# A change to a kernel

A Trainium2 kernel in Tile. Each change is traced through the code before it is run; then its result is given, and at the end why.

## The inputs

From the reference program:

~~~python
D_MODEL = 1024
BATCH = 1
SEQ = 512
DEPTH = 2
D_BRANCH = 512
M_HEADS = 4
M_HEAD_DIM = D_BRANCH // M_HEADS
M_CHUNK = 64
M_CONV = 4
R_BLOCKS = 8
R_BLOCK_DIM = D_BRANCH // R_BLOCKS
R_CONV = 4
R_C = 8.0
A_HEADS = 8
A_HEAD_DIM = D_BRANCH // A_HEADS
IDX_HEADS = 8
IDX_DIM = 64
TOPK_MAX = 256
Q_BLOCK = 128
ROPE_THETA = 10000.0
D_FF = 3 * D_MODEL
FFN_CONV = 3
EPS = 1e-6
IN_SPLITS = (
    2 * D_BRANCH,
    D_BRANCH,
    D_BRANCH,
    M_HEADS,
    M_HEADS,
    D_BRANCH,
    D_BRANCH,
    D_BRANCH,
    D_BRANCH,
    D_BRANCH,
    IDX_HEADS * IDX_DIM,
    IDX_DIM,
    IDX_HEADS,
    3 * D_MODEL,
)
N_IN = sum(IN_SPLITS)
kernel_name = 'hybrid_mlstm_rglru_dsa_trunk'
~~~

The reference program's inputs, by name, type and shape:

~~~text
x: float32 [1, 512, 1024]
positions: int32 [1, 512]
norm_mix: float32 [2, 1024]
w_in: float32 [2, 1024, 8272]
mlstm_conv_w: float32 [2, 4, 1024]
mlstm_conv_b: float32 [2, 1024]
mlstm_i_bias: float32 [2, 4]
mlstm_f_bias: float32 [2, 4]
mlstm_norm: float32 [2, 512]
rglru_conv_w: float32 [2, 4, 512]
rglru_conv_b: float32 [2, 512]
rglru_w_a: float32 [2, 8, 64, 64]
rglru_b_a: float32 [2, 512]
rglru_w_x: float32 [2, 8, 64, 64]
rglru_b_x: float32 [2, 512]
rglru_lambda: float32 [2, 512]
w_branch: float32 [2, 3, 512, 1024]
w_out: float32 [2, 1024, 1024]
norm_ffn: float32 [2, 1024]
ffn_up: float32 [2, 1024, 6144]
ffn_conv_w: float32 [2, 3, 3072]
ffn_conv_b: float32 [2, 3072]
ffn_down: float32 [2, 3072, 1024]
norm_final: float32 [1024]
~~~

## The kernel

This version passes the check below. Parts that the changes do not touch are left out, as marked.

~~~python
from contextlib import ExitStack, nullcontext
from types import SimpleNamespace
import numpy as np
import concourse.bass as bass
import concourse.tile as tile
from concourse import mybir
from concourse._compat import with_exitstack
F32 = mybir.dt.float32
FR = mybir.dt.float32r
BF = mybir.dt.bfloat16
I32 = mybir.dt.int32
AF = mybir.ActivationFunctionType
ALU = mybir.AluOpType
PSUM = bass.MemoryType.PSUM
P = 128
S = 512
D = 1024
NT = S // P
KD = D // P
DFF = 3072
NH = DFF // P
HC = 8
EPS = 1e-6
NEG = -1.0e30
GONE = -3.0e38
OFF = dict(qk=0, v=1024, o=1536, i=2048, f=2052, rx=2056, rg=2568, aq=3080, ak=3592, av=4104,
           qi=4616, ki=5128, w=5192, ga=5200, gb=6224, gc=7248)
C_MW, C_MB, C_RW, C_RB, C_BA, C_BX, C_LAM, C_FW, C_FB, C_IB, C_FBI, C_MN = 0, 32, 40, 56, 60, 64, 68, 72, 144, 168, 169, 170
NCH = 174
K_ID, K_MQ, K_MS, K_INV = 0, 128, 256, 384
NK = 385
SECTIONS = ("mv", "sm", "rx", "qk", "qi", "q", "k", "av", "mo")
@with_exitstack
def tile_trunk(ctx, tc, x, pos, wts, chan, rgw, const, norm_mix, norm_ffn, norm_final, out, depth=2, dbg=None):
    nc = tc.nc
    V, A, T, G = nc.vector, nc.scalar, nc.tensor, nc.gpsimd
    def pool(name, bufs, **kw):
        return ctx.enter_context(tc.tile_pool(name=name, bufs=bufs, **kw))
    one = pool("one", 1)
    wp = pool("wp", 3)
    rawp = pool("rawp", 2)
    slot = pool("slot", 1)
    m1p = pool("m1", 3)
    two = pool("two", 2)
    sml = pool("sml", 2)
    dram = pool("dram", 1, space=bass.MemoryType.DRAM)
    psA = pool("psA", 4, space=PSUM)
    psS = pool("psS", 2, space=PSUM)
    psT = pool("psT", 1, space=PSUM)
    psO = pool("psO", 1, space=PSUM)
    def accA():
        return psA.tile([P, 512], F32, tag="A", name="A")
    def accS():
        return psS.tile([P, 512], F32, tag="s", name="s")
    def accT():
        return psT.tile([P, 512], F32, tag="t", name="t")
    def accO():
        return psO.tile([P, 512], F32, tag="o", name="o")
    def S1(tag, shape=(P, 4, 512), dt=F32):
        return slot.tile(list(shape), dt, tag=tag, name=tag)
    def m1(dt=F32):
        return m1p.tile([P, 512], dt, tag="m1", name="m1")
    def tw(tag, shape=(P, 512), dt=F32):
        return two.tile(list(shape), dt, tag=tag, name=tag)
    xh = one.tile([P, KD, S], FR, name="xh")
    xl = one.tile([P, KD, S], FR, name="xl")
    kst = one.tile([P, NK], F32, name="kst")
    cosT = one.tile([P, S], F32, name="cosT")
    sinT = one.tile([P, S], F32, name="sinT")
    half = one.tile([P, 4], F32, name="half")
    res = {}
    def new_x():
        res["x"] = [S1(g, (P, 2, D)) for g in ("S11", "S12")]
    def X(t, cs=slice(0, D)):
        return res["x"][t // 2][:, t % 2, cs]
    new_x()
    nc.sync.dma_start(out=X(0), in_=x[0:P, :])
    ident = kst[:, K_ID:K_ID + P]
    V.memset(half, -0.5)
    warm = sml.tile([P, 1], F32, tag="rs", name="warm")
    A.activation(out=warm, in_=half[:, 0:1], func=AF.Square)
    wz = S1("S9", (P, 512), BF)
    V.memset(wz, 0.0)
    for _ in range(18):
        T.matmul(accS(), lhsT=wz[:, 0:P], rhs=wz, start=True, stop=True)
    nu = wts.shape[0]
    st = dict(dma=0, spl=0, use=0, slot=0)
    raws, spl, alt = {}, {}, {}
    def dma_to(n):
        while st["dma"] < min(n, nu):
            u = st["dma"]
            r = rawp.tile([P, 1024], F32, tag="raw", name="raw")
            nc.sync.dma_start(out=r, in_=wts[u])
            raws[u] = r
            st["dma"] += 1
    def split_to(n):
        while st["spl"] < min(n, nu):
            u = st["spl"]
            dma_to(u + 1)
            r = raws.pop(u)
            if u in alt:
                both = slot.tile([P, 2, 1024], FR, tag=alt.pop(u), name="wx")
                h, l = both[:, 0, :], both[:, 1, :]
            else:
                h = wp.tile([P, 1024], FR, tag="wh", name="wh")
                l = wp.tile([P, 1024], FR, tag="wl", name="wl")
            with tc.high_priority():
                A.activation(out=h, in_=r, func=AF.Copy)
                V.tensor_tensor(out=l, in0=r, in1=h.bitcast(F32), op=ALU.subtract)
            spl[u] = (h, l)
            st["spl"] += 1
    def unit(ahead=3):
        u = st["use"]
        st["use"] += 1
        split_to(u + ahead)
        dma_to(st["spl"] + 2)
        return spl.pop(u)
    def hl_split(ps, h, l):
        a = A.activation(out=h, in_=ps, func=AF.Copy)
        v = V.tensor_tensor(out=l, in0=ps, in1=h.bitcast(F32), op=ALU.subtract)
        return a, v
    def after(ins):
        return tc.issue_after(getattr(ins, "ins", ins))
    streams = []
    def pump():
        st["slot"] += 1
        for g in list(streams):
            if g[1]:
                with tc.high_priority():
                    r = next(g[0], None)
            else:
                r = next(g[0], None)
            if r is None:
                streams.remove(g)
    def run(g, high=True):
        streams.append((g, high))
    def drain():
        while streams:
            pump()
    def steps(fns, wait=0):
        for _ in range(wait):
            yield 1
        for f in fns:
            f()
            yield 1
    def f_mm(ps, w, b_h, b_l, nk):
        wh, wl = w
        n = 3 * nk
        i = 0
        for k in range(nk):
            for a, b in ((wl, b_h), (wh, b_l)):
                T.matmul(ps, lhsT=a[:, k, :], rhs=b[:, k, :], start=(i == 0), stop=False)
                i += 1
                if i == 12 and n > 12:
                    pump()
        for k in range(nk):
            i += 1
            T.matmul(ps, lhsT=wh[:, k, :], rhs=b_h[:, k, :], start=False, stop=(i == n))
        pump()
    def f_group():
        h, l = unit()
        ps = accA()
        f_mm(ps, (h.rearrange("p (k c) -> p k c", c=P), l.rearrange("p (k c) -> p k c", c=P)), xh, xl, KD)
        return ps
    def f_halves(mid):
        ws = [[w.rearrange("p (k c) -> p k c", c=P) for w in unit()] for _ in range(2)]
        ps = [accA(), accA()]
        for n in range(2):
            ts = slice(n * 256, (n + 1) * 256)
            for i, (w, p) in enumerate(zip(ws, ps)):
                f_mm(p[:, ts], w, xh[:, :, ts], xl[:, :, ts], KD)
                if n == 0:
                    mid[i]()
        return ps
    def t_block(ps, a_h, a_l, ws, t, start, stop):
        i, n, tt = 0, 6 * len(ws), slice(t * P, (t + 1) * P)
        for k0, h, l in ws:
            for j in range(2):
                for a, b in ((a_h, l), (a_l, h), (a_h, h)):
                    i += 1
                    T.matmul(ps, lhsT=a[k0 + j][:, tt], rhs=b[:, j, :], start=(start and i == 1), stop=(stop and i == n))
                    if i == 12 and n > 12:
                        pump()
    def t_units(k0, n, ahead):
        ws = []
        for u in range(n):
            h, l = unit(ahead)
            ws.append((k0 + 2 * u, h.rearrange("p (k c) -> p k c", c=512), l.rearrange("p (k c) -> p k c", c=512)))
        return ws
    def t_section(a_h, a_l, evac, hook=None, spare=()):
        ps = []
        alt.update({st["use"] + 5 + i: tag for i, tag in enumerate(spare)})
        for half_ in range(2):
            ws = t_units(4 * half_, 2, 3)
            for t in range(NT):
                if half_ == 0:
                    ps.append(accA())
                t_block(ps[t], a_h, a_l, ws, t, half_ == 0, half_ == 1)
                if half_ == 1:
                    evac(t, ps[t])
                elif hook and t in hook:
                    hook[t]()
                pump()
                if half_ and spare and t < 2:
                    split_to(st["use"] + 3 + t)
                    dma_to(st["spl"] + 2)
    def t_whole(a_h, a_l, evac, hook=None):
        ws = t_units(0, 4, 1)
        turned = {}
        for t in range(NT):
            ps = accA()
            with after(turned[t - 2]) if t - 2 in turned else nullcontext():
                t_block(ps, a_h, a_l, ws, t, True, True)
            a, v = evac(t, ps)
            if hook:
                turned[t] = hook(t)
            pump()
            with after(a), after(v):
                split_to(st["use"] + t if 0 < t < 3 else 0)
    XH = [xh[:, k, :] for k in range(KD)]
    XL = [xl[:, k, :] for k in range(KD)]
    class Norm:
        def __init__(self, row, tags, first=False):
            self.tags, self.xn, self.first = tags, {}, first
            self.g = slot.tile([P, D], F32, tag="S8", name="grow")
            (nc.sync if first else nc.scalar).dma_start(out=self.g, in_=row.partition_broadcast(P))
        def rows(self, t, sink=None):
            with tc.high_priority():
                xn = slot.tile([P, D], F32, tag=self.tags[t % len(self.tags)], name="xn")
                ss = sml.tile([P, 2], F32, tag="ss", name="ss")
                rs = sml.tile([P, 1], F32, tag="rs", name="rs")
                lo, hi = slice(0, 512), slice(512, D)
                if self.first and t == 0:
                    V.tensor_tensor_reduce(out=xn[:, lo], in0=X(t, lo), in1=X(t, lo), scale=1.0, scalar=0.0,
                                           op0=ALU.mult, op1=ALU.add, accum_out=ss[:, 0:1])
                else:
                    A.activation(out=xn[:, hi], in_=X(t, lo), func=AF.Square, accum_out=ss[:, 0:1])
                V.tensor_tensor(out=xn[:, lo], in0=X(t, lo), in1=self.g[:, lo], op=ALU.mult)
# ... lines 239 to 241 left out
                G.tensor_tensor(out=rs, in0=rs, in1=half[:, 0:1], op=ALU.pow)
                a = A.activation(out=xn[:, lo], in_=xn[:, lo], func=AF.Copy, scale=rs)
                v = V.scalar_tensor_tensor(out=xn[:, hi], in0=X(t, hi), scalar=rs, in1=self.g[:, hi],
                                       op0=ALU.mult, op1=ALU.mult)
                if sink:
                    for cs in (lo, hi):
                        sink(t, cs, xn[:, cs])
            self.xn[t] = xn
            return a, v
        def turn(self, t):
            def f():
                xn = self.xn.pop(t)
                with tc.high_priority():
                    for n in range(2):
                        ps = accS()
                        for c in range(4):
                            k = 4 * n + c
                            ins = T.transpose(ps[:, c * P:(c + 1) * P], xn[:, k * P:(k + 1) * P], ident)
                        self.last = hl_split(ps.rearrange("p (c t) -> p c t", c=4), xh[:, 4 * n:4 * n + 4, t * P:(t + 1) * P],
                                             xl[:, 4 * n:4 * n + 4, t * P:(t + 1) * P])
                return ins
            return f
    def to_F(src, t, H, L):
        ps = accT()
        for c in range(4):
            T.transpose(ps[:, c * P:(c + 1) * P], src[:, c * P:(c + 1) * P], ident)
        p3 = ps.rearrange("p (c t) -> p c t", c=4)
        hl_split(p3, H[:, :, t * P:(t + 1) * P], L[:, :, t * P:(t + 1) * P])
    def rope_tables():
        pi_ = m1(I32)
        nc.scalar.dma_start(out=pi_, in_=pos.partition_broadcast(P))
        ang = tw("th")
        V.tensor_copy(out=ang, in_=pi_)
        V.tensor_scalar(out=ang, in0=ang, scalar1=kst[:, K_INV:K_INV + 1], scalar2=None, op0=ALU.mult)
        tau = 2.0 * np.pi
        parts, rest = [], tau
        for bits in (8, 8, 8):
            e = np.floor(np.log2(rest)) - (bits - 1)
            v = float(np.floor(rest / 2.0 ** e) * 2.0 ** e)
            parts.append(v)
            rest -= v
        parts.append(float(np.float32(rest)))
        magic = 1.5 * 2.0 ** 23
        for sc in (4096.0, 1.0):
            n = tw("g1")
            V.tensor_scalar(out=n, in0=ang, scalar1=float(np.float32(1.0 / (tau * sc))), scalar2=magic,
                            op0=ALU.mult, op1=ALU.add)
            V.tensor_scalar(out=n, in0=n, scalar1=-magic, scalar2=None, op0=ALU.add)
            for v in parts:
                V.scalar_tensor_tensor(out=ang, in0=n, scalar=-v * sc, in1=ang, op0=ALU.mult, op1=ALU.add)
        lim = 3.1415925
        V.tensor_scalar(out=ang, in0=ang, scalar1=lim, scalar2=-lim, op0=ALU.min, op1=ALU.max)
        A.activation(out=sinT, in_=ang, func=AF.Sin)
        V.scalar_tensor_tensor(out=ang, in0=ang, scalar=-1.0, in1=ang, op0=ALU.mult, op1=ALU.min)
        V.tensor_scalar(out=ang, in0=ang, scalar1=float(np.float32(np.pi / 2)), scalar2=None, op0=ALU.add)
        A.activation(out=cosT, in_=ang, func=AF.Sin)
        res["cs"] = dram.tile([2, P, S], F32, name="cs")
        for n, tab in enumerate((cosT, sinT)):
            G.dma_start(out=res["cs"][n], in_=tab)
    def conv(ps, ch, cw, cb, ntap, step):
        acc = m1()
        with tc.high_priority():
            A.activation(out=acc, in_=ps, func=AF.Identity, scale=ch[:, cw + (ntap - 1) * step:cw + (ntap - 1) * step + 1],
                         bias=ch[:, cb:cb + 1])
            for d in range(1, ntap):
                j = ntap - 1 - d
                V.scalar_tensor_tensor(out=acc[:, d:], in0=ps[:, :S - d], scalar=ch[:, cw + j * step:cw + j * step + 1],
                                       in1=acc[:, d:], op0=ALU.mult, op1=ALU.add)
        return acc
    def softplus(sp, lam):
        u, w_, q1 = sp[:, 0, :], sp[:, 1, :], sp[:, 2, :]
        V.scalar_tensor_tensor(out=u, in0=lam, scalar=-1.0, in1=lam, op0=ALU.mult, op1=ALU.max)
        A.activation(out=u, in_=u, func=AF.Exp, scale=-1.0)
        V.tensor_scalar(out=w_, in0=u, scalar1=1.0, scalar2=None, op0=ALU.add)
        V.scalar_tensor_tensor(out=u, in0=w_, scalar=-1.0, in1=u, op0=ALU.add, op1=ALU.subtract)
        V.reciprocal(out=q1, in_=w_)
        V.tensor_tensor(out=u, in0=u, in1=q1, op=ALU.mult)
        A.activation(out=w_, in_=w_, func=AF.Ln)
        V.tensor_tensor(out=w_, in0=w_, in1=u, op=ALU.subtract)
    def rope_pair(place):
        for g in range(2):
            pa = f_group()
            pb = f_group()
            dh, dl = [dram.tile([2, 32, 4, S], F32, tag=n, name=n, bufs=2) for n in ("dh", "dl")]
            for half_, (u, v, op) in enumerate(((pa, pb, ALU.subtract), (pb, pa, ALU.add))):
                a, b = m1(), tw("th", dt=FR)
                b32 = b.bitcast(F32)
                with tc.high_priority():
                    V.tensor_tensor(out=a, in0=u, in1=cosT, op=ALU.mult)
                    V.tensor_tensor(out=b32, in0=v, in1=sinT, op=ALU.mult)
# ... lines 332 to 339 left out
    for l in range(depth):
# ... lines 341 to 354 left out
        ch = two.tile([P, NCH], F32, tag="ch", name="ch")
        nc.scalar.dma_start(out=ch, in_=chan[l])
        e = SimpleNamespace()
        F_ = slice(96, 100)
        R_ = slice(64, 68)
        def sec_mv():
            e.mv = S1("S3", (P, NT, 4, 129))
            V.memset(e.mv[:, :, :, 128:129], 1.0)
            def ev(t, ps):
                with tc.high_priority():
                    A.activation(out=e.mv[:, t, :, 0:128], in_=ps.rearrange("p (h d) -> p h d", h=4), func=AF.Copy)
            t_section(XH, XL, ev, mv_post)
        def sec_sm():
# ... lines 368 to 371 left out
            e.ki = one.tile([P, 2, S], FR, tag="ki", name="ki")
            cs = S1("S10", (P, 3, S))
            kf = cs[:, 2, :]
            smF = one.tile([P, S], F32, tag="wk", name="smF")
# ... lines 376 to 381 left out
            def k_turn():
                a, b = m1(), m1()
                for o0, o1, op in ((0, 32, ALU.subtract), (32, 0, ALU.add)):
                    V.tensor_tensor(out=a[o0:o0 + 32], in0=kf[o0:o0 + 32], in1=cs[o0:o0 + 32, 0, :], op=ALU.mult)
                    V.tensor_tensor(out=b[o0:o0 + 32], in0=kf[o1:o1 + 32], in1=cs[o1:o1 + 32, 1, :], op=ALU.mult)
                    V.tensor_tensor(out=a[o0:o0 + 32], in0=a[o0:o0 + 32], in1=b[o0:o0 + 32], op=op)
                hl_split(a[0:64], e.ki[0:64, 0, :], e.ki[0:64, 1, :])
                G.dma_start(out=e.ki[64:128].bitcast(F32), in_=e.ki[0:64].bitcast(F32))
# ... lines 390 to 417 left out
            e.gd = dram.tile([4, S], F32, name="gd")
# ... lines 419 to 421 left out
            def w_turn():
                pw = accT()
                for t in range(NT):
                    T.transpose(pw[:, 32 * t:32 * t + 32], smF[64:96, t * P:(t + 1) * P], kst[64:96, K_ID + 64:K_ID + 96])
                e.wT = one.tile([P, NT, 8], F32, tag="wT", name="wT")
                V.tensor_scalar(out=e.wT, in0=pw[:, 0:128].rearrange("p (t c) -> p t c", c=32)[:, :, 4:12],
                                scalar1=float(np.float32(8.0 ** -0.5)), scalar2=0.125, op0=ALU.mult, op1=ALU.mult)
            def b_turn():
                pw = accT()
                for j in range(10):
                    T.transpose(pw[:, 4 * j:4 * j + 4], e.Br[R_, j * P:(j + 1) * P], kst[R_, K_ID + 64:K_ID + 68])
                for j in range(4):
                    T.transpose(pw[:, 40 + 4 * j:44 + 4 * j], mm[R_, j * P:(j + 1) * P], kst[R_, K_ID + 64:K_ID + 68])
                e.BT = one.tile([P, 14, 4], F32, tag="BT", name="BT")
                V.tensor_copy(out=e.BT, in_=pw[:, 0:56].rearrange("p (b h) -> p b h", h=4))
            run(steps([w_turn, b_turn, k_turn], 8))
        def sec_qi():
            e.qi = [S1("S4", dt=FR), S1("S5", dt=FR)]
            def place(g, dh, dl):
                t = e.qi[g]
                return (t[0:64], dh), (t[64:128], dl)
            rope_pair(place)
        def sec_q():
            e.q = [S1("S7", dt=FR), S1("S11", dt=FR)]
            def place_q(g, dh, dl):
                t = e.q[g]
                return (t[0:64], dh), (t[64:128], dl)
            def place_k(g, dh, dl):
                if not e.k:
                    while not e.mixed:
                        pump()
                    e.k = [S1("S12", dt=FR), S1("S1", dt=FR)]
                    e.kl = [S1("S2", dt=FR), S1("S10", dt=FR)]
                return [(t[r], d) for t, d in ((e.k[g], dh), (e.kl[g], dl)) for r in (slice(0, 64), slice(64, 128))]
            rope_pair(place_q)
            rope_pair(place_k)
        def sec_av():
            e.av = S1("S6")
            def ev(t, ps):
                with tc.high_priority():
                    A.activation(out=e.av[:, t, :], in_=ps, func=AF.Copy)
            t_section(XH, XL, ev)
        def sec_mo():
            e.yaH, e.yaL = S1("S4", dt=FR), S1("S5", dt=FR)
            mn = sml.tile([P, 4], F32, tag="mn", name="mn")
# ... lines 467 to 482 left out
        def g_scores():
            for t in (1, 2, 3):
                W = (t + 1) * P
# ... lines 486 to 505 left out
        def g_topk():
            for _ in range(3):
# ... lines 508 to 510 left out
                W = (t + 1) * P
                wk = one.tile([P, S], F32, tag="wk", name="wk")
                src = sc
                for i in range(16):
                    m8 = sml.tile([P, 8], F32, tag="m8", name="m8")
# ... lines 516 to 524 left out
                bt = one.tile([P, W], BF, tag=f"bias{t}", name="bias")
# ... lines 526 to 530 left out
        def sec_qk():
            e.qkF = [S1("S1"), S1("S2")]
            for c in range(8):
                ps = f_group()
                acc = conv(ps, ch, C_MW + c, C_MB + c, 4, 8)
                th = tw("th")
                A.activation(out=th, in_=acc, func=AF.Tanh, scale=0.5)
                V.scalar_tensor_tensor(out=e.qkF[c // 4][:, c % 4, :], in0=th, scalar=1.0, in1=acc, op0=ALU.add,
                                       op1=ALU.mult)
        def g_mlstm():
# ... lines 541 to 543 left out
            def num(h, tb, SD):
                po = accO()
                for sb in range(tb + 1):
                    T.matmul(po[:, 0:129], lhsT=SD[:, sb * P:(sb + 1) * P], rhs=e.mv[:, sb, h, :],
                             start=(sb == 0), stop=(sb == tb))
                dd = sml.tile([P, 1], F32, tag="dd", name="dd")
                V.tensor_scalar(out=dd, in0=po[:, 128:129], scalar1=e.BT[:, 10 + tb, h:h + 1], scalar2=None, op0=ALU.max)
                V.scalar_tensor_tensor(out=dd, in0=po[:, 128:129], scalar=-1.0, in1=dd, op0=ALU.mult, op1=ALU.max)
                rc = sml.tile([P, 1], F32, tag="rc", name="rc")
                V.reciprocal(out=rc, in_=dd)
                A.activation(out=e.hn[:, tb, h * P:(h + 1) * P], in_=po[:, 0:128], func=AF.Identity, scale=rc)
            def spread(h):
                mb = tw("g3")
                G.dma_start(out=mb, in_=e.gd[h:h + 1, :].partition_broadcast(P))
                return mb
# ... lines 559 to 561 left out
            for h in range(4):
                mb = nxt
                for tb in range(NT):
# ... lines 565 to 567 left out
                    W = (tb + 1) * P
                    Dt = tw("D")
                    dm = two.tile([P, P], F32, tag="dmb", name="dmb")
# ... lines 571 to 581 left out
                    SD = tw("g2")
# ... lines 583 to 590 left out
            for tb in range(4):
                bs = sml.tile([P, 4, 6], F32, tag="bs", name="bs")
                ba = sml.tile([P, 4, 2], F32, tag="ba", name="ba")
# ... lines 594 to 596 left out
                rs = sml.tile([P, 4], F32, tag="rs4", name="rs4")
                V.tensor_scalar(out=rs, in0=ba[:, :, 1], scalar1=EPS, scalar2=None, op0=ALU.add)
                rp = sml.tile([P, 4], F32, tag="rp4", name="rp4")
# ... lines 600 to 604 left out
        def g_attn():
# ... lines 606 to 610 left out
            while todo or stage1 or stage2:
                if stage2:
# ... lines 613 to 619 left out
                    if hs[-1] == 7:
                        rc = sml.tile([P, 8], F32, tag="rca", name="rca")
# ... lines 622 to 634 left out
                if todo and (todo[0][0] == 0 or st["slot"] >= e.done.get(todo[0][0], 1 << 30) + 1):
                    t, hs = todo.pop(0)
                    if hs[0] == 0:
                        sums[t] = sml.tile([P, 8], F32, tag="sums", name="sums", bufs=3)
                    W, N = (t + 1) * P, max((t + 1) * P, 256)
                    ps, lg, pt = accS(), tw("g1"), tw("g2")
                    mx = sml.tile([P, 2], F32, tag="mx", name="mx")
                    for i, h in enumerate(hs):
                        q = e.q[h // 4][:, h % 4, t * P:(t + 1) * P]
                        T.matmul(ps[:, i * N:(i + 1) * N], lhsT=q, rhs=e.k[h // 4][:, h % 4, :N], start=True, stop=False)
                        T.matmul(ps[:, i * N:(i + 1) * N], lhsT=q, rhs=e.kl[h // 4][:, h % 4, :N], start=False, stop=True)
                    for i in range(len(hs)):
                        V.tensor_tensor_reduce(out=lg[:, i * N:i * N + W], in0=ps[:, i * N:i * N + W], in1=e.bias[t],
                                               scale=-0.125, scalar=3.0e38, op0=ALU.add, op1=ALU.min,
                                               accum_out=mx[:, i:i + 1])
                    for i, h in enumerate(hs):
                        A.activation(out=pt[:, i * N:i * N + W], in_=lg[:, i * N:i * N + W], func=AF.Exp, scale=-1.0,
                                     bias=mx[:, i:i + 1], accum_out=sums[t][:, h:h + 1])
                    stage1.append((t, hs, [pt[:, i * N:] for i in range(len(hs))]))
                yield 1
            e.ycH, e.ycL = S1("S6", dt=FR), S1("S7", dt=FR)
            for t in range(NT):
                to_F(e.yc[:, t, :], t, e.ycH, e.ycL)
                yield 1
        def g_rg(accs, R, U, H):
            hr = S1("S10")
            for c in range(4):
                while c not in accs:
                    yield 1
                pg = accS()
                T.matmul(pg, lhsT=e.rw[:, c, :], rhs=accs[c], start=True, stop=True)
                A.activation(out=R[:, c, :], in_=pg, func=AF.Identity, bias=ch[:, C_BA + c:C_BA + c + 1])
                yield 1
                pg = accS()
                T.matmul(pg, lhsT=e.rw[:, 4 + c, :], rhs=accs[c], start=True, stop=True)
                A.activation(out=U[:, c, :], in_=pg, func=AF.Tanh, scale=0.5, bias=e.bx[:, c:c + 1])
                V.scalar_tensor_tensor(out=U[:, c, :], in0=U[:, c, :], scalar=1.0, in1=accs[c], op0=ALU.add, op1=ALU.mult)
                yield 1
            A.activation(out=R, in_=R, func=AF.Sigmoid)
            yield 1
            for c in range(4):
                A.activation(out=H[:, c, :], in_=R[:, c, :], func=AF.Tanh, scale=e.sp8[:, 0, c:c + 1])
                A.activation(out=R[:, c, :], in_=R[:, c, :], func=AF.Exp, scale=e.sp8[:, 1, c:c + 1])
                sq = tw("sc")
                A.activation(out=sq, in_=R[:, c, :], func=AF.Square)
                V.scalar_tensor_tensor(out=H[:, c, :], in0=sq, scalar=1.0, in1=H[:, c, :], op0=ALU.add, op1=ALU.mult)
# ... lines 681 to 690 left out
        def sec_rx():
            sp = sml.tile([P, 3, 4], F32, tag="sp", name="sp")
            lam = ch[:, C_LAM:C_LAM + 4]
            with after(nrm.last[0]):
                softplus(sp, lam)
            w_ = sp[:, 1, :]
            e.sp8 = sml.tile([P, 2, 4], F32, tag="sp8", name="sp8")
            V.tensor_scalar(out=e.sp8[:, 0, :], in0=lam, scalar1=-1.0, scalar2=0.0, op0=ALU.mult, op1=ALU.max)
            V.tensor_tensor(out=e.sp8[:, 0, :], in0=e.sp8[:, 0, :], in1=w_, op=ALU.add)
            V.tensor_scalar(out=e.sp8[:, 0, :], in0=e.sp8[:, 0, :], scalar1=8.0, scalar2=None, op0=ALU.mult)
            V.tensor_scalar(out=e.sp8[:, 1, :], in0=e.sp8[:, 0, :], scalar1=-1.0, scalar2=None, op0=ALU.mult)
            e.bx = sml.tile([P, 4], F32, tag="bx", name="bx")
            V.tensor_scalar(out=e.bx, in0=ch[:, C_BX:C_BX + 4], scalar1=0.5, scalar2=None, op0=ALU.mult)
            e.rw = S1("S7", (P, 8, P))
            nc.scalar.dma_start(out=e.rw, in_=rgw[l].rearrange("p (a c) -> p a c", c=P))
            e.hr = dram.tile([P, 4, S], F32, name="hr")
            accs = {}
            run(g_rg(accs, S1("S4"), S1("S5"), S1("S6")), False)
            for c in range(4):
                accs[c] = conv(f_group(), ch, C_RW + c, C_RB + c, 4, 4)
        def branch(n, YH, YL):
            ths = {}
            def gate(j):
                pg = f_group()
                th = tw("th")
                with tc.high_priority():
                    A.activation(out=th, in_=pg, func=AF.Tanh, scale=0.5)
                ths[j] = th
            gate(0)
            for j in range(8):
                if j % 2 == 0:
                    ws = [w.rearrange("p (j k c) -> p j k c", j=2, c=P) for w in unit()]
                if j < 7:
                    gate(j + 1)
                pp = accA()
                f_mm(pp, [w[:, j % 2] for w in ws], YH, YL, 4)
                dst = e.mer[j // 4][:, j % 4, :]
                with tc.high_priority():
                    if n == 0:
                        V.scalar_tensor_tensor(out=dst, in0=ths[j], scalar=1.0, in1=pp, op0=ALU.add, op1=ALU.mult)
                    else:
                        tp = m1()
                        V.scalar_tensor_tensor(out=tp, in0=ths[j], scalar=1.0, in1=pp, op0=ALU.add, op1=ALU.mult)
                        V.tensor_tensor(out=dst, in0=dst, in1=tp, op=ALU.add)
                    if n == 2:
                        A.activation(out=MH[j], in_=dst, func=AF.Copy, scale=0.5)
                        V.scalar_tensor_tensor(out=ML[j], in0=dst, scalar=0.5, in1=MH[j].bitcast(F32),
                                               op0=ALU.mult, op1=ALU.subtract)
        e.todo, e.bias, e.k, e.mixed, e.gated = [], {}, None, False, False
        sec_mv()
        sec_sm()
# ... lines 742 to 745 left out
        run(g_scores())
        run(g_topk(), False)
        sec_q()
        sec_av()
        e.gated = sec_mo()
        run(g_attn())
        e.mer = [S1("S3"), S1("S8")]
        branch(0, e.yaH, e.yaL)
        ybH, ybL = S1("S4", dt=FR), S1("S5", dt=FR)
        ge = [tw(n) for n in ("D", "D", "sc", "sc")]
        for c in range(4):
            ps = f_group()
            with tc.high_priority():
                last = A.activation(out=ge[c], in_=ps, func=AF.Copy)
        with tc.high_priority():
            with after(last):
                for c in range(4):
                    A.activation(out=ge[c], in_=ge[c], func=AF.Gelu_apprx_tanh)
            for c in range(4):
                hr = m1()
                G.dma_start(out=hr, in_=e.hr[:, c, :])
                V.tensor_tensor(out=ge[c], in0=ge[c], in1=hr, op=ALU.mult)
                hl_split(ge[c], ybH[:, c, :], ybL[:, c, :])
        branch(1, ybH, ybL)
        if dbg:
            print("streams left", len(streams), st["slot"])
        drain()
        new_x()
        for i in range(2):
            G.dma_start(out=res["x"][i], in_=res["src"][2 * i * P:(2 * i + 2) * P, :].rearrange("(t p) d -> p t d", p=P))
        mhl = [S1(g, dt=FR) for g in ("S4", "S5", "S1", "S2")]
        MH = [mhl[j // 4][:, j % 4, :] for j in range(8)]
        ML = [mhl[2 + j // 4][:, j % 4, :] for j in range(8)]
        branch(2, e.ycH, e.ycL)
        def add_x(n, then=None):
            def ev(t, ps):
                d = X(t, slice(n * 512, (n + 1) * 512))
                with tc.high_priority():
                    V.tensor_tensor(out=d, in0=d, in1=ps, op=ALU.add)
                return then(t) if then else None
            return ev
        nrm = Norm(norm_ffn[l:l + 1, :], ("S9", "S6"))
        t_section(MH, ML, add_x(0), spare=("S7", "S10", "S3"))
        t_whole(MH, ML, add_x(1, nrm.rows), lambda t: nrm.turn(t)())
        ffn_mid = (lambda: 0, lambda: 0)
        tags = (("S4", "S6", "S5", "S9"), ("S1", "S2", "S3", "S7"))
        nch = NH // HC
        for cidx in range(nch):
            tg = tags[cidx % 2]
            hh = [S1(tg[0], dt=FR), S1(tg[1], dt=FR)]
            hl = [S1(tg[2], dt=FR), S1(tg[3], dt=FR)]
            for i in range(HC):
                m = cidx * HC + i
                if m == 0:
                    pg, pu = f_halves(ffn_mid)
                else:
                    pg = f_group()
                acc = conv(pg, ch, C_FW + m, C_FB + m, 3, 24)
                ge = tw("th")
                A.activation(out=ge, in_=acc, func=AF.Gelu_apprx_tanh)
                if m:
                    pu = f_group()
                hd = m1()
                with tc.high_priority():
                    V.tensor_tensor(out=hd, in0=ge, in1=pu, op=ALU.mult)
                hl_split(hd, hh[i // 4][:, i % 4, :], hl[i // 4][:, i % 4, :])
            HH = [hh[i // 4][:, i % 4, :] for i in range(HC)]
            HL = [hl[i // 4][:, i % 4, :] for i in range(HC)]
            end, last = cidx == nch - 1, l == depth - 1
            if end:
                nrm = Norm(norm_final[0:1, :] if last else norm_mix[l + 1:l + 2, :], ("S1", "S2"))
            t_section(HH, HL, add_x(0), spare=("S3", "S7", "S10") if end else ())
            if not end:
                t_section(HH, HL, add_x(1))
            elif not last:
                res["src"] = dram.tile([S, D], F32, name="xs")
                def keep(t):
                    G.dma_start(out=res["src"][t * P:(t + 1) * P, :], in_=X(t))
                    return nrm.rows(t)
                t_whole(HH, HL, add_x(1, keep), lambda t: nrm.turn(t)())
                mv_post = {}
            else:
                def sink(t, cs, xn):
                    nc.sync.dma_start(out=out[t * P:(t + 1) * P, cs], in_=xn)
                t_whole(HH, HL, add_x(1, lambda t: nrm.rows(t, sink)))
def _pack(w_in, w_branch, w_out, ffn_up, ffn_down, depth):
    units = []
    def f_unit(w, cols):
        k = w.shape[0] // P
        return w[:, cols].reshape(k, P, len(cols)).transpose(1, 0, 2).reshape(P, -1)
    def t_units(w, cols):
        for k0 in range(0, w.shape[0], 256):
            units.append(w[k0:k0 + 256, cols].reshape(2, P, 512).transpose(1, 0, 2).reshape(P, 1024))
    for l in range(depth):
        w = w_in[l]
        def r(o, n):
            return np.arange(o, o + n)
        def f_sec(name, n):
            for c in range(n // P):
                units.append(f_unit(w, r(OFF[name] + c * P, P)))
        def rope_sec(name):
            for g in range(2):
                for e in range(2):
                    cols = np.stack([r(OFF[name] + h * 64 + e * 32, 32) for h in range(4 * g, 4 * g + 4)], 1).ravel()
                    units.append(f_unit(w, cols))
        def branch(b, g):
            units.append(f_unit(w, r(OFF[g], P)))
            for j in range(8):
                if j % 2 == 0:
                    wb = w_branch[l, b][:, j * P:(j + 2) * P].reshape(4, P, 2, P).transpose(1, 2, 0, 3)
                    units.append(wb.reshape(P, 1024))
                if j < 7:
                    units.append(f_unit(w, r(OFF[g] + (j + 1) * P, P)))
        sm = np.zeros((D, P), w.dtype)
        sm[:, 0:64] = w[:, OFF["ki"]:OFF["ki"] + 64]
        sm[:, 64:68] = w[:, OFF["i"]:OFF["i"] + 4]
        sm[:, 68:76] = w[:, OFF["w"]:OFF["w"] + 8]
        sm[:, 96:100] = w[:, OFF["f"]:OFF["f"] + 4]
        secs = dict(mv=lambda: t_units(w, r(OFF["v"], 512)), sm=lambda: units.append(f_unit(sm, r(0, P))),
                    qk=lambda: f_sec("qk", 1024), qi=lambda: rope_sec("qi"),
                    q=lambda: rope_sec("aq"), k=lambda: rope_sec("ak"), av=lambda: t_units(w, r(OFF["av"], 512)),
                    mo=lambda: f_sec("o", 512), rx=lambda: f_sec("rx", 512))
        for name in SECTIONS:
            secs[name]()
        branch(0, "ga")
        f_sec("rg", 512)
        branch(1, "gb")
        branch(2, "gc")
        for n in range(2):
            t_units(w_out[l], r(n * 512, 512))
        for c in range(NH // HC):
            for i in range(HC):
                m = c * HC + i
                units.append(f_unit(ffn_up[l], r(m * P, P)))
                units.append(f_unit(ffn_up[l], r(DFF + m * P, P)))
            for n in range(2):
                t_units(ffn_down[l][c * HC * P:(c + 1) * HC * P], r(n * 512, 512))
    return np.ascontiguousarray(np.stack(units))
def _chan(a, depth):
    ch = np.zeros((depth, P, NCH), np.float32)
    def put(c0, v, n):
        ch[:, :, c0:c0 + n] = v.reshape(depth, n, P).transpose(0, 2, 1)
    put(C_MW, a["mlstm_conv_w"], 32)
    put(C_MB, a["mlstm_conv_b"], 8)
    put(C_RW, a["rglru_conv_w"], 16)
    put(C_RB, a["rglru_conv_b"], 4)
    put(C_BA, a["rglru_b_a"], 4)
    put(C_BX, a["rglru_b_x"], 4)
    put(C_LAM, a["rglru_lambda"], 4)
    put(C_FW, a["ffn_conv_w"], 72)
    put(C_FB, a["ffn_conv_b"], 24)
    put(C_MN, a["mlstm_norm"], 4)
    ch[:, 64:68, C_IB] = a["mlstm_i_bias"]
    ch[:, 96:100, C_FBI] = a["mlstm_f_bias"]
    return ch
def _rgw(a, depth):
    w = np.zeros((depth, P, 8, P), np.float32)
    for n, k in enumerate(("rglru_w_a", "rglru_w_x")):
        for b in range(8):
            r0 = 64 * (b % 2)
            w[:, r0:r0 + 64, 4 * n + b // 2, r0:r0 + 64] = a[k][:, b]
    return w.reshape(depth, P, 8 * P)
def _const():
    k = np.zeros((P, NK), np.float32)
    i = np.arange(P)
    k[:, K_ID:K_ID + P] = np.eye(P)
    k[:, K_MQ:K_MQ + P] = np.where(i[None, :] > i[:, None], NEG, 0.0)
    k[:, K_MS:K_MS + P] = np.where(i[None, :] < i[:, None], NEG, 0.0)
    inv = np.float32(10000.0) ** (-np.arange(0, 64, 2, dtype=np.float32) / np.float32(64))
    k[:, K_INV] = inv[i // 4]
    return k
def prepare(inputs, depth):
    a = {k: np.asarray(v) for k, v in inputs.items()}
    return {
        "x": np.ascontiguousarray(a["x"][0]),
        "pos": np.ascontiguousarray(a["positions"]),
        "wts": _pack(a["w_in"], a["w_branch"], a["w_out"], a["ffn_up"], a["ffn_down"], depth),
        "chan": _chan(a, depth),
        "rgw": _rgw(a, depth),
        "const": _const(),
        "norm_mix": np.ascontiguousarray(a["norm_mix"]),
        "norm_ffn": np.ascontiguousarray(a["norm_ffn"]),
        "norm_final": np.ascontiguousarray(a["norm_final"][None, :]),
    }
def kernel(**inputs):
    import concourse.bacc as _bacc
    from concourse.bass_utils import run_bass_kernel_spmd as _run
    depth = 2
    arrays = prepare(inputs, depth)
    nc = _bacc.Bacc("TRN2", target_bir_lowering=False, num_devices=1)
    feeds, args = {}, []
    for name, arr in arrays.items():
        feeds[f"in_{name}_dram"] = arr
        args.append(nc.dram_tensor(f"in_{name}_dram", arr.shape, mybir.dt.from_np(arr.dtype), kind="ExternalInput").ap())
    out = nc.dram_tensor("out_0_dram", (S, D), F32, kind="ExternalOutput").ap()
    with tile.TileContext(nc, schedule_with_timeline_sim=True) as tc:
        tile_trunk(tc, *args, out)
    r = _run(nc, [feeds], core_ids=[0])
    return r.results[0]["out_0_dram"].reshape(1, S, D)
~~~

## The check

Each version is built for the chip and then run in the instruction-level simulator with its race detector on. The run must end, and the outputs must be finite and agree with the reference within bounds. A version can fail by a data race, a semaphore race, a deadlock, NaN or inf, wrong values, a read of memory that it has not written, or a refusal by the build. The simulator fills memory that was never written with NaN and refuses most reads of bytes that still belong to an earlier tile. Tile gives a tile its slot at its first write; tiles of one tag take their slots in the order in which the code first writes them, while other ready work may be reordered; a deadlock over slots is found when the kernel is built. The race detector takes semaphore waits and drains, with what follows from them, as order. Queue order serves between TensorE's matmuls and transposes, except in the row-tile case below; on another engine it does not order a compute instruction's write after an earlier compute instruction's read, whatever the distance. It also counts as data races, when nothing orders them, two engines on one PSUM bank and 32-partition quadrant, reads included; two matmuls from different row tiles of one tiling mode into one bank and quadrant; and two Pool instructions in which different Q7 cores both read or both write the same 16 partitions, the cores being counted from each operand's start partition. A wait on an engine's compute instruction covers its earlier compute instructions. Most reads of SBUF or PSUM bytes last written under another tensor's name are refused, padding included.

## Change 1, to the kernel above

~~~diff
--- before.py
+++ after.py
@@ -29,6 +29,7 @@
 NCH = 174
 K_ID, K_MQ, K_MS, K_INV = 0, 128, 256, 384
 NK = 385
+QUADS = {(0, 2), (1, 0), (1, 2), (2, 0), (2, 2)}
 SECTIONS = ("mv", "sm", "rx", "qk", "qi", "q", "k", "av", "mo")
 @with_exitstack
 def tile_trunk(ctx, tc, x, pos, wts, chan, rgw, const, norm_mix, norm_ffn, norm_final, out, depth=2, dbg=None):
@@ -83,31 +84,64 @@
     V.memset(wz, 0.0)
     for _ in range(18):
         T.matmul(accS(), lhsT=wz[:, 0:P], rhs=wz, start=True, stop=True)
-    nu = wts.shape[0]
+    per = wts.shape[0] // depth
+    plan = []
+    for l in range(depth):
+        u = l * per
+        ffn = u + per - (NH // HC) * 3 * HC
+        plan += [(u + i, None) for i in range(ffn - u)]
+        u = ffn
+        for c in range(NH // HC):
+            for g in range(HC // 2):
+                if (c, 2 * g) in QUADS:
+                    nxt = [(u + 4 + i, None) for i in range(4)]
+                    plan += [(u, o) for o in "abcde"] + nxt[:1] + [(u, o) for o in "fg"] + nxt[1:]
+                elif (c, 2 * g - 2) not in QUADS:
+                    plan += [(u + i, None) for i in range(4)]
+                u += 4
+            plan += [(u + i, None) for i in range(HC)]
+            u += HC
+    nu = len(plan)
     st = dict(dma=0, spl=0, use=0, slot=0)
-    raws, spl, alt = {}, {}, {}
+    raws, spl, alt, quad = {}, {}, {}, {}
     def dma_to(n):
         while st["dma"] < min(n, nu):
-            u = st["dma"]
-            r = rawp.tile([P, 1024], F32, tag="raw", name="raw")
-            nc.sync.dma_start(out=r, in_=wts[u])
-            raws[u] = r
+            i = st["dma"]
+            u, op = plan[i]
+            if op is None:
+                r = rawp.tile([P, 1024], F32, tag="raw", name="raw")
+                nc.sync.dma_start(out=r, in_=wts[u])
+                raws[i] = r
+            elif op in "abcd":
+                k = "abcd".index(op)
+                if k % 2 == 0:
+                    quad[u, k], quad[u, k + 1] = (lambda t: (t[:, 0, :], t[:, 1, :]))(
+                        slot.tile([P, 2, 1024], F32, tag=("S8", "S10")[k // 2], name="quad"))
+                nc.sync.dma_start(out=quad[u, k], in_=wts[u + k])
             st["dma"] += 1
     def split_to(n):
         while st["spl"] < min(n, nu):
-            u = st["spl"]
-            dma_to(u + 1)
-            r = raws.pop(u)
-            if u in alt:
-                both = slot.tile([P, 2, 1024], FR, tag=alt.pop(u), name="wx")
+            i = st["spl"]
+            dma_to(i + 1)
+            u, op = plan[i]
+            if op is None:
+                r, add = raws.pop(i), None
+            else:
+                r, add = {"a": (0, None), "b": (0, 1), "c": (1, 2), "d": (3, None), "e": (0, 2), "f": (2, None),
+                          "g": (0, 3)}[op]
+                r, add = quad[u, r], None if add is None else quad[u, add]
+            if i in alt:
+                both = slot.tile([P, 2, 1024], FR, tag=alt.pop(i), name="wx")
                 h, l = both[:, 0, :], both[:, 1, :]
             else:
                 h = wp.tile([P, 1024], FR, tag="wh", name="wh")
                 l = wp.tile([P, 1024], FR, tag="wl", name="wl")
             with tc.high_priority():
+                if add is not None:
+                    V.tensor_tensor(out=r, in0=r, in1=add, op=ALU.add)
                 A.activation(out=h, in_=r, func=AF.Copy)
                 V.tensor_tensor(out=l, in0=r, in1=h.bitcast(F32), op=ALU.subtract)
-            spl[u] = (h, l)
+            spl[i] = (h, l)
             st["spl"] += 1
     def unit(ahead=3):
         u = st["use"]
@@ -172,6 +206,15 @@
                 if n == 0:
                     mid[i]()
         return ps
+    def q_mm(ps, x, start=True, stop=True):
+        h, l = [w.rearrange("p (k c) -> p k c", c=2 * P) for w in unit()]
+        for j in range(2):
+            i = 0
+            for k in range(4):
+                for a, b in ((l, 0), (h, 1), (h, 0)):
+                    i += 1
+                    T.matmul(ps[:, j * 256:(j + 1) * 256], lhsT=a[:, k, j * P:(j + 1) * P], rhs=x[b][:, k, :],
+                             start=start and i == 1, stop=stop and i == 12)
     def t_block(ps, a_h, a_l, ws, t, start, stop):
         i, n, tt = 0, 6 * len(ws), slice(t * P, (t + 1) * P)
         for k0, h, l in ws:
@@ -788,27 +831,83 @@
         t_section(MH, ML, add_x(0), spare=("S7", "S10", "S3"))
         t_whole(MH, ML, add_x(1, nrm.rows), lambda t: nrm.turn(t)())
         ffn_mid = (lambda: 0, lambda: 0)
-        tags = (("S4", "S6", "S5", "S9"), ("S1", "S2", "S3", "S7"))
+        q4 = lambda a, n: a[:, 4 * (n % 2):4 * (n % 2) + 4, 256 * (n // 2):256 * (n // 2) + 256]
+        xq = {n: (q4(xh, n), q4(xl, n)) for n in range(4)}
+        def x_sums():
+            qa, qb = [S1(g, (P, 2, 4, 256)) for g in ("S8", "S10")]
+            a = [qa[:, 0], qa[:, 1], qb[:, 0], qb[:, 1]]
+            for n in (2, 3, 0, 1):
+                V.tensor_tensor(out=a[n], in0=xq[n][0].bitcast(F32), in1=xq[n][1].bitcast(F32), op=ALU.add)
+            for key, g, d, i0, i1, op in (("b", "S1", 3, 2, 3, ALU.subtract), ("c", "S2", 2, 0, 2, ALU.subtract),
+                                          ("e", "S3", 0, 3, 0, ALU.subtract), ("f", "S7", 1, 1, 0, ALU.add)):
+                V.tensor_tensor(out=a[d], in0=a[i0], in1=a[i1], op=op)
+                o = S1(g, (P, 2, 4, 256), dt=FR)
+                hl_split(a[d], o[:, 0], o[:, 1])
+                xq[key] = (o[:, 0], o[:, 1])
+        def hidden(i, m, src, pu):
+            acc = conv(src, ch, C_FW + m, C_FB + m, 3, 24)
+            ge = tw("th")
+            A.activation(out=ge, in_=acc, func=AF.Gelu_apprx_tanh)
+            if pu is None:
+                pu = f_group()
+            hd = m1()
+            with tc.high_priority():
+                V.tensor_tensor(out=hd, in0=ge, in1=pu, op=ALU.mult)
+            hl_split(hd, hh[i // 4][:, i % 4, :], hl[i // 4][:, i % 4, :])
+        def quads(i, m):
+            pa, pc, pd, pb = accT(), accS(), accS(), accO()
+            gt = one.tile([P, 2, S], F32, tag="ki", name="gate")
+            p1, u2, tm = tw("g3"), tw("g1"), tw("g2")
+            up = [tw("D"), tw("D")]
+            three = lambda ps: ps.rearrange("p (j t) -> p j t", j=2)
+            q_mm(pa, xq[0])
+            with tc.high_priority():
+                A.activation(out=p1, in_=pa, func=AF.Copy)
+            q_mm(pc, xq["b"])
+            q_mm(pd, xq["c"])
+            q_mm(pa, xq[1], start=False)
+            with tc.high_priority():
+                A.activation(out=gt[:, :, 0:256], in_=three(pa), func=AF.Copy)
+            q_mm(pb, xq["e"])
+            with tc.high_priority():
+                V.tensor_tensor(out=u2, in0=p1, in1=pb, op=ALU.add)
+                V.tensor_tensor(out=tm, in0=u2, in1=pd, op=ALU.add)
+                for j in range(2):
+                    cs = slice(j * 256, (j + 1) * 256)
+                    V.tensor_tensor(out=up[j][:, 256:512], in0=pc[:, cs], in1=tm[:, cs], op=ALU.subtract)
+            pg = f_group()
+            q_mm(pc, xq["f"], start=False)
+            with tc.high_priority():
+                for j in range(2):
+                    cs = slice(j * 256, (j + 1) * 256)
+                    V.tensor_tensor(out=up[j][:, 0:256], in0=pc[:, cs], in1=u2[:, cs], op=ALU.subtract)
+            q_mm(pd, xq[3], start=False)
+            with tc.high_priority():
+                V.tensor_tensor(out=gt[:, :, 256:512], in0=three(pd), in1=three(u2), op=ALU.add)
+            for j in range(2):
+                hidden(i + j, m + j, gt[:, j, :], up[j])
+            return pg
         nch = NH // HC
         for cidx in range(nch):
-            tg = tags[cidx % 2]
-            hh = [S1(tg[0], dt=FR), S1(tg[1], dt=FR)]
-            hl = [S1(tg[2], dt=FR), S1(tg[3], dt=FR)]
-            for i in range(HC):
+            hh = [S1("S4", dt=FR), S1("S6", dt=FR)]
+            hl = [S1("S5", dt=FR), S1("S9", dt=FR)]
+            i, pg = 0, None
+            while i < HC:
                 m = cidx * HC + i
+                if (cidx, i) in QUADS:
+                    pg = quads(i, m)
+                    i += 2
+                    continue
+                pu = None
                 if m == 0:
                     pg, pu = f_halves(ffn_mid)
-                else:
+                elif pg is None:
                     pg = f_group()
-                acc = conv(pg, ch, C_FW + m, C_FB + m, 3, 24)
-                ge = tw("th")
-                A.activation(out=ge, in_=acc, func=AF.Gelu_apprx_tanh)
-                if m:
-                    pu = f_group()
-                hd = m1()
-                with tc.high_priority():
-                    V.tensor_tensor(out=hd, in0=ge, in1=pu, op=ALU.mult)
-                hl_split(hd, hh[i // 4][:, i % 4, :], hl[i // 4][:, i % 4, :])
+                hidden(i, m, pg, pu)
+                pg = None
+                i += 1
+                if m == 0:
+                    x_sums()
             HH = [hh[i // 4][:, i % 4, :] for i in range(HC)]
             HL = [hl[i // 4][:, i % 4, :] for i in range(HC)]
             end, last = cidx == nch - 1, l == depth - 1
@@ -874,10 +973,15 @@
         for n in range(2):
             t_units(w_out[l], r(n * 512, 512))
         for c in range(NH // HC):
-            for i in range(HC):
+            for i in range(0, HC, 2):
                 m = c * HC + i
-                units.append(f_unit(ffn_up[l], r(m * P, P)))
-                units.append(f_unit(ffn_up[l], r(DFF + m * P, P)))
+                if (c, i) in QUADS:
+                    for k, o in ((0, 0), (0, DFF), (D // 2, DFF), (D // 2, 0)):
+                        units.append(f_unit(ffn_up[l][k:k + D // 2], r(o + m * P, 2 * P)))
+                    continue
+                for n in (m, m + 1):
+                    units.append(f_unit(ffn_up[l], r(n * P, P)))
+                    units.append(f_unit(ffn_up[l], r(DFF + n * P, P)))
             for n in range(2):
                 t_units(ffn_down[l][c * HC * P:(c + 1) * HC * P], r(n * 512, 512))
     return np.ascontiguousarray(np.stack(units))
~~~

### Trace

1. The hunks, in order.
 - `QUADS`: five (chunk, even index) pairs.
 - `plan`: maps a stream index to (unit, op). `nu = len(plan)`.
 - `dma_to`: ops a to d write `quad` tiles [P,2,1024] F32, tag S8 for k=0,1 and S10 for k=2,3.
 - `split_to`: optional in-place add on a quad half, then wh/wl (pool `wp`, 3 buffers per tag).
 - `q_mm`: 24 matmuls into one [P,512] PSUM tile, two column halves.
 - `x_sums`: tiles qa (S8), qb (S10), outputs S1, S2, S3, S7.
 - `quads`: PSUM t, s, s, o; SBUF tags ki, g3, g1, g2, D, D.
 - Loop: hh/hl are always S4, S6, S5, S9.
 - `_pack`: quad pairs packed as four half-K, 256-column units.

2. Plan counts. Each chunk has 16 + 8 = 24 units and three chunks make 72, which equals `(NH // HC) * 3 * HC`. For c=0: g=0 is plain (4 entries). g=1 is `(0, 2)`, giving a b c d e, nxt0, f, g, nxt1..3. g=2 is skipped since `(0, 2)` is in QUADS. g=3 is plain. With B the first FFN index: B, B+1 serve m=0, B+2, B+3 serve m=1, B+4=a, B+5=b, B+6=c, B+7=d, B+8=e, B+9=nxt0, B+10=f, B+11=g. `quads` consumes a, b, c, d, e, `f_group`, f, g, the same order.

3. Is the algebra right? Name weights G0, U0, U1, G1 (k=0..3) and inputs x0..x3. In-place adds give b=G0+U0, c=U0+U1, e=G0+U0+U1, g=that+G1. The inputs are xb=x2-x3, xc=x0-x2, xe=x2-x3-x0, xf=x1+xe. Then u2=G0x0+e·xe, and tm=u2+c·xc=G0(x2-x3)-(U0+U1)x3. pc-tm=U0x2+U1x3, correct for up at t1. pc+U1·xf-u2=U0x0+U1x1, correct. pd+g·x3+u2=G0x2+G1x3, correct. The algebra holds if PSUM accumulates as assumed.

4. Does PSUM accumulate so? In `q_mm`, `start=start and i == 1` is true once for j=0 and again for j=1, in one 2 KiB bank. The Trainium skill's PSUM page says a first-flag matmul clears the written bits of the whole bank in the quadrants written. After `q_mm(pa, xq[0])` the bits of columns 0:256 are clear and those of 256:512 set. Then `q_mm(pa, xq[1], start=False)` overwrites columns 0:256 with its first product, so G0x0 is lost there. pc with f and pd with g lose their first terms likewise. On a chip this would give finite wrong values.

5. Who takes slot S8, and in what order? `Norm` writes grow (S8) first. `t_whole` splits at most to B+2 and issues no DMA beyond that. `f_halves` for m=0 calls `unit()` with use=B: `split_to(B+3)`, then `dma_to(st["spl"] + 2)` = `dma_to(B+5)`, which covers index B+4 = "a". That call makes the quad tile on S8 and writes its first half. The second `unit()` gives `dma_to(B+6)`, writing "b", the other half of the same tile. Only after `f_halves` and `hidden(0, ...)` does `if m == 0: x_sums()` run, and its qa is first written then. So the S8 order is grow, quad(0,1), qa.

6. When is quad(0,1) released? Its last accessor is the split of g, `"g": (0, 3)`, which adds into quad half 0 and reads it for wh and wl. So qa can be written only after the split of g.

7. Can g be split without qa? The wh tiles come in order with three buffers. The splits of a and b do not need qa. a is used with `xq[0]` and frees. xb comes from `a[3]`, built from `a[2]` and `a[3]`, both in qb (S10). The quad tile on S10 is made at c, first reached at m=1 by `dma_to(B+7)`, after `x_sums` wrote qb, so that order is sound by itself. If the scheduler runs the b branch ahead of the blocked writes to qa, b frees as well.

8. The remaining units: c needs `xq["c"]` = `a[0] - a[2]`, and `a[0]` lies in qa. d needs only `xq[1]` and may free. e needs `xq["e"]`, which reads `a[0]`. nxt0 needs only xh, xl. f needs `xq["f"]`, which reads `a[1]` and `a[0]`. Even with the most generous reordering, the three `wh` slots end up held by c, e and f, each awaiting a matmul that needs qa. g then has no slot.

9. Is there another route for g? The `alt` entries are `st["use"] + 5 + i` set in `t_section(MH, ML, ..., spare=...)`, which name the last three w_out units, not B+11. So g uses `wp`. The cycle is: qa waits for the release of quad(0,1); that waits for g's split; that waits for a wh slot; that waits for a matmul on c, e or f; that waits for qa. It holds on every schedule.

10. Does the build refuse something earlier, on emission? The quad tile, qa, qb and outputs are 8 KiB per partition, which those tags already hold. `gate` is [P,2,512] F32, the size of `ki`. `three(pa)` and `gt[:, :, 0:256]` both have shape [P,2,256]. `q_mm` has K=128, 128 columns of lhsT and 256 of rhs, in one bank. The VectorE adds and subtracts of `quads` take at most one PSUM input: `p1` and `pb`, `u2` and `pd`, `pc` and `tm`, `pc` and `u2`. The operands of `x_sums` are [P,4,256] in SBUF. Nothing illegal shows.

11. Other reads. `up` halves are both written before `hd`. `gt` is written in both time halves before `conv`. `pg` returned from `quads` lives in pool A with four buffers. These close.

12. Weighing: the repeated start flag of step 4 is a fault too, but it shows only in a run. The S8 cycle of steps 5 to 9 is met first, when the build allots slots, and no order of ready work avoids it. The forecast is that the build reports a deadlock over slots, with qa of `x_sums` waiting behind the prefetched quad tile.

Verdict before the run: it deadlocks (chance of passing: 2 in 100).

### Result

The version deadlocked.

~~~text
DeadlockException: Deadlock detected!
Tile S8_5006 (needed by I-5010, InstTensorTensor from kernel.py::840) is waiting for a slot of tag 'S8' (without tag= or offset=, a tile's tag is its name) of pool 'slot' (bufs=1); all of that tag's slots are held by quad_4891.
Tile quad_5032 (needed by I-5033, InstDMACopy from kernel.py::120) is waiting for a slot of tag 'S10' of pool 'slot' (bufs=1); all of that tag's slots are held by S10_5007.
Tile raw_5267 (needed by I-5268, InstDMACopy from kernel.py::113) is waiting for a slot of tag 'raw' (without tag= or offset=, a tile's tag is its name) of pool 'rawp' (bufs=2); all of that tag's slots are held by raw_5144, raw_5232.
If the tiles on a line above must be live at the same time, raise bufs= for their tag or give some of them another tag.
  line 1045, in kernel: with tile.TileContext(nc, schedule_with_timeline_sim=True) as tc:
~~~

## Why change 1 failed

Another version passed the same check. Against the failing version:

~~~diff
--- before.py
+++ after.py
@@ -29,7 +29,7 @@
 NCH = 174
 K_ID, K_MQ, K_MS, K_INV = 0, 128, 256, 384
 NK = 385
-QUADS = {(0, 2), (1, 0), (1, 2), (2, 0), (2, 2)}
+QUADS = {(0, 4), (1, 0), (1, 4), (2, 0), (2, 4)}
 SECTIONS = ("mv", "sm", "rx", "qk", "qi", "q", "k", "av", "mo")
 @with_exitstack
 def tile_trunk(ctx, tc, x, pos, wts, chan, rgw, const, norm_mix, norm_ffn, norm_final, out, depth=2, dbg=None):
@@ -206,7 +206,7 @@
                 if n == 0:
                     mid[i]()
         return ps
-    def q_mm(ps, x, start=True, stop=True):
+    def q_mm(ps, x, start=True):
         h, l = [w.rearrange("p (k c) -> p k c", c=2 * P) for w in unit()]
         for j in range(2):
             i = 0
@@ -214,7 +214,8 @@
                 for a, b in ((l, 0), (h, 1), (h, 0)):
                     i += 1
                     T.matmul(ps[:, j * 256:(j + 1) * 256], lhsT=a[:, k, j * P:(j + 1) * P], rhs=x[b][:, k, :],
-                             start=start and i == 1, stop=stop and i == 12)
+                             start=start and j == 0 and i == 1, stop=j == 1 and i == 12,
+                             skip_group_check=True)
     def t_block(ps, a_h, a_l, ws, t, start, stop):
         i, n, tt = 0, 6 * len(ws), slice(t * P, (t + 1) * P)
         for k0, h, l in ws:
@@ -887,6 +888,7 @@
             for j in range(2):
                 hidden(i + j, m + j, gt[:, j, :], up[j])
             return pg
+        x_sums()
         nch = NH // HC
         for cidx in range(nch):
             hh = [S1("S4", dt=FR), S1("S6", dt=FR)]
@@ -906,8 +908,6 @@
                 hidden(i, m, pg, pu)
                 pg = None
                 i += 1
-                if m == 0:
-                    x_sums()
             HH = [hh[i // 4][:, i % 4, :] for i in range(HC)]
             HL = [hl[i // 4][:, i % 4, :] for i in range(HC)]
             end, last = cidx == nch - 1, l == depth - 1
~~~

The message names both halves of the cycle. `f_halves` calls `unit()` twice. Their `dma_to(st["spl"] + 2)` reaches stream entries B+4 and B+5, where B is the first FFN entry. These are ops "a" and "b", so quad(0,1) (quad_4891) takes the one S8 slot. Only afterwards does `if m == 0: x_sums()` run; its qb takes S10 (S10_5007), and qa (S8_5006) must wait.

Quad(0,1) frees only after op g, `"g": (0, 3)`, which also needs quad half 3. That half lies in the second quad tile (quad_5032), which waits for S10. S10 frees only when qb is finished, but `("c", "S2", 2, 0, 2, ALU.subtract)` combines `a[0]`, in qa, with `a[2]`, in qb. So qa waits on quad(0,1), that on quad(2,3), that on qb, and that on qa. The raw line is likely a consequence.

The deciding rule comes from the stated behaviour of the build and the message: one slot per tag, granted in written order at first write. Calling `x_sums()` before the chunk loop gives qa S8 ahead of any quad DMA, a cure. The new `QUADS` also moves the first "a" to B+8, which alone would likely break the cycle (not run).

On a chip. The build stops while the instructions are being ordered, so no program exists and nothing reaches a chip.

The trace in hindsight. The S8 order was right, but the closing link was wrong. Steps 5 and 6 decided it.

Step 7 is false: "that order is sound by itself". quad(2,3) waits on qb, whose release needs qa.

Step 8 is false: "d needs only `xq[1]` and may free", and the slots "end up held by c, e and f". Ops c, d, e and f all read quad half 2 or 3, which never gets a slot, so none can be split.

Step 9's cycle through "a wh slot" falls with it.

Step 2 checked only c=0 and missed that (1,0),(1,2) and (2,0),(2,2) are adjacent: the plan puts nxt1..3 where the second `quads` takes its "a". The passing set spaces them.

Step 4's repeated start flag is absent from the passing version; neither of these two faults was reached.

To carry over. When a prefetch starts writing tiles in single-slot tags that a setup routine also uses, find the exact `unit()` call whose lookahead first writes them, and follow every tag's release through both tiles, including what supplies each combined operand.
